# A change to a kernel

A Trainium2 kernel in Tile for eight cores. Each change is traced through the code before it is run; then its result is given, and at the end why.

## The reference

~~~python
import jax, jax.numpy as jnp
from jax import lax
import numpy as np
D_MODEL = 1024
BATCH = 1
SEQ = 256
DEPTH = 2
CHUNK = 64
D_MIX = D_MODEL
POOL_WINDOWS = (2, 4, 8, 16)
N_POOL_GROUPS = len(POOL_WINDOWS)
D_POOL = D_MIX // 4
POOL_GC = D_POOL // N_POOL_GROUPS
D_SGU = D_MIX // 2
SGU_HEADS = 4
SGU_HD = D_SGU // SGU_HEADS
SGU_BLOCK = 128
D_CONV = D_MIX - D_POOL - D_SGU
CONV_W = 3
D_IN = D_POOL + 2 * D_SGU + 3 * D_CONV
SPLITS = (D_POOL, D_POOL + D_SGU, D_POOL + 2 * D_SGU, D_POOL + 2 * D_SGU + D_CONV, D_POOL + 2 * D_SGU + 2 * D_CONV)
D_FF = (7 * D_MODEL) // 2
N_EXPERTS = 8
TOP_K = 2
N_DENSE = (DEPTH + 1) // 2
N_MOE = DEPTH // 2
EPS = 1e-6
kernel_name = "hybrid_pool_sgu_shortconv_moe"
def rmsnorm(x, g):
    xf = x.astype(jnp.float32)
    y = xf * lax.rsqrt(jnp.mean(xf * xf, axis=-1, keepdims=True) + EPS)
    return (y * g.astype(jnp.float32)).astype(x.dtype)
def layernorm(x, g, b):
    xf = x.astype(jnp.float32)
    mu = jnp.mean(xf, axis=-1, keepdims=True)
    var = jnp.mean(jnp.square(xf - mu), axis=-1, keepdims=True)
    y = (xf - mu) * lax.rsqrt(var + EPS)
    return (y * g.astype(jnp.float32) + b.astype(jnp.float32)).astype(x.dtype)
def swiglu(h, w_gate, w_up, w_down):
    return (jax.nn.silu(h @ w_gate) * (h @ w_up)) @ w_down
def pool_mixer(a, pool_w, pool_scale):
    bsz, seq, _ = a.shape
    af = a.astype(jnp.float32).reshape(bsz, seq, N_POOL_GROUPS, POOL_GC)
    cs = jnp.cumsum(af, axis=1)
    pos = jnp.arange(seq)
    outs = []
    for g, w in enumerate(POOL_WINDOWS):
        c = cs[:, :, g]
        c_prev = jnp.pad(c, ((0, 0), (w, 0), (0, 0)))[:, :seq]
        count = jnp.minimum(pos + 1, w).astype(jnp.float32)[None, :, None]
        outs.append((c - c_prev) / count - af[:, :, g])
    d = jnp.stack(outs, axis=2).astype(a.dtype)
    y = jnp.einsum("bsgc,gcd->bsgd", d, pool_w)
    return y.reshape(bsz, seq, D_POOL) * pool_scale
def sgu_mixer(u, v, ln_g, ln_b, w_s, b_s):
    bsz, seq, _ = u.shape
    n_blk = seq // SGU_BLOCK
    vn = layernorm(v, ln_g, ln_b).reshape(bsz, n_blk, SGU_BLOCK, SGU_HEADS, SGU_HD)
    cid = jnp.arange(SGU_BLOCK) // CHUNK
    mask = (cid[:, None] >= cid[None, :]).astype(w_s.dtype)
    mixed = jnp.einsum("hij,bnjhc->bnihc", w_s * mask, vn) + b_s.T[None, None, :, :, None]
    return u * mixed.reshape(bsz, seq, D_SGU)
def short_conv_mixer(gb, gc, xc, conv_w):
    z = gc * xc
    zc = lax.conv_general_dilated(
        z, conv_w[:, None, :], window_strides=(1,), padding=[(CONV_W - 1, 0)],
        dimension_numbers=("NWC", "WIO", "NWC"), feature_group_count=D_CONV)
    return gb * zc
def token_mixer(h, w_in, pool_w, pool_scale, sgu_ln_g, sgu_ln_b, sgu_w, sgu_b, conv_w, group_g, w_out):
    p = h @ w_in
    a, u, v, gb, gc, xc = jnp.split(p, list(SPLITS), axis=-1)
    y_a = pool_mixer(a, pool_w, pool_scale)
    y_b = sgu_mixer(u, v, sgu_ln_g, sgu_ln_b, sgu_w, sgu_b)
    y_c = short_conv_mixer(gb, gc, xc, conv_w)
    y = jnp.concatenate([
        rmsnorm(y_a, group_g[:D_POOL]),
        rmsnorm(y_b, group_g[D_POOL:D_POOL + D_SGU]),
        rmsnorm(y_c, group_g[D_POOL + D_SGU:]),
    ], axis=-1)
    return y @ w_out
def moe_ffn(h, router_w, router_b, w_gate, w_up, w_down):
    bsz, seq, d = h.shape
    t = h.reshape(bsz * seq, d)
    logits = t.astype(jnp.float32) @ router_w.astype(jnp.float32) + router_b.astype(jnp.float32)
    top_v, top_i = lax.top_k(logits, TOP_K)
    gates = jax.nn.softmax(top_v, axis=-1)
    combine = jnp.sum(jax.nn.one_hot(top_i, N_EXPERTS, dtype=jnp.float32) * gates[..., None], axis=1)
    out = jnp.zeros((bsz * seq, d), jnp.float32)
    for e in range(N_EXPERTS):
        y_e = swiglu(t, w_gate[e], w_up[e], w_down[e])
        out = out + combine[:, e:e + 1] * y_e.astype(jnp.float32)
    return out.astype(h.dtype).reshape(bsz, seq, d)
def setup_float32(seed: int = 0) -> dict:
    key = jax.random.key(0)
    ks = jax.random.split(key, 24)
    def nrm(k, shape, scale):
        return jax.random.normal(k, shape, jnp.float32) * scale
    return {
        "x": nrm(ks[0], (BATCH, SEQ, D_MODEL), 1.0),
        "norm1_g": 1.0 + nrm(ks[1], (DEPTH, D_MODEL), 0.05),
        "w_in": nrm(ks[2], (DEPTH, D_MODEL, D_IN), D_MODEL ** -0.5),
        "pool_w": nrm(ks[3], (DEPTH, N_POOL_GROUPS, POOL_GC, POOL_GC), POOL_GC ** -0.5),
        "pool_scale": 1.0 + nrm(ks[4], (DEPTH, D_POOL), 0.1),
        "sgu_ln_g": 1.0 + nrm(ks[5], (DEPTH, D_SGU), 0.05),
        "sgu_ln_b": nrm(ks[6], (DEPTH, D_SGU), 0.02),
        "sgu_w": nrm(ks[7], (DEPTH, SGU_HEADS, SGU_BLOCK, SGU_BLOCK), SGU_BLOCK ** -0.5),
        "sgu_b": 1.0 + nrm(ks[8], (DEPTH, SGU_HEADS, SGU_BLOCK), 0.05),
        "conv_w": nrm(ks[9], (DEPTH, CONV_W, D_CONV), CONV_W ** -0.5),
        "group_g": 1.0 + nrm(ks[10], (DEPTH, D_MIX), 0.05),
        "w_out": nrm(ks[11], (DEPTH, D_MIX, D_MODEL), D_MIX ** -0.5),
        "norm2_g": 1.0 + nrm(ks[12], (DEPTH, D_MODEL), 0.05),
        "ffn_w_gate": nrm(ks[13], (N_DENSE, D_MODEL, D_FF), D_MODEL ** -0.5),
        "ffn_w_up": nrm(ks[14], (N_DENSE, D_MODEL, D_FF), D_MODEL ** -0.5),
        "ffn_w_down": nrm(ks[15], (N_DENSE, D_FF, D_MODEL), D_FF ** -0.5),
        "router_w": nrm(ks[16], (N_MOE, D_MODEL, N_EXPERTS), D_MODEL ** -0.5),
        "router_b": nrm(ks[17], (N_MOE, N_EXPERTS), 0.01),
        "moe_w_gate": nrm(ks[18], (N_MOE, N_EXPERTS, D_MODEL, D_FF), D_MODEL ** -0.5),
        "moe_w_up": nrm(ks[19], (N_MOE, N_EXPERTS, D_MODEL, D_FF), D_MODEL ** -0.5),
        "moe_w_down": nrm(ks[20], (N_MOE, N_EXPERTS, D_FF, D_MODEL), D_FF ** -0.5),
        "final_g": 1.0 + nrm(ks[21], (D_MODEL,), 0.05),
    }
def reference_float32(x, norm1_g, w_in, pool_w, pool_scale, sgu_ln_g, sgu_ln_b, sgu_w, sgu_b, conv_w,
              group_g, w_out, norm2_g, ffn_w_gate, ffn_w_up, ffn_w_down, router_w, router_b,
              moe_w_gate, moe_w_up, moe_w_down, final_g):
    for l in range(DEPTH):
        h = rmsnorm(x, norm1_g[l])
        x = x + token_mixer(h, w_in[l], pool_w[l], pool_scale[l], sgu_ln_g[l], sgu_ln_b[l],
                            sgu_w[l], sgu_b[l], conv_w[l], group_g[l], w_out[l])
        h = rmsnorm(x, norm2_g[l])
        j = l // 2
        if l % 2 == 0:
            x = x + swiglu(h, ffn_w_gate[j], ffn_w_up[j], ffn_w_down[j])
        else:
            x = x + moe_ffn(h, router_w[j], router_b[j], moe_w_gate[j], moe_w_up[j], moe_w_down[j])
    return rmsnorm(x, final_g)
_drawn_inputs = setup_float32
def setup_float32(seed=0):
    import zlib
    import numpy as np
    out = dict(_drawn_inputs(seed))
    spreads = {}
    factors = {'sgu_ln_b': 3.386, 'router_b': 4.577}
    for name, (base, spread) in spreads.items():
        noise = np.random.default_rng([zlib.crc32(name.encode()), seed]).standard_normal(out[name].shape)
        drawn = base * np.exp(spread * noise) if base else spread * noise
        out[name] = __import__('jax').numpy.asarray(drawn.astype(out[name].dtype))
    for name, factor in factors.items():
        out[name] = (out[name] * factor).astype(out[name].dtype)
    return out
def setup_inputs():
    return {k: jnp.asarray(v).astype(jnp.bfloat16) for k, v in setup_float32(0).items()}
def reference(**inputs):
    out = reference_float32(**{k: v.astype(jnp.float32) for k, v in inputs.items()})
    return jax.tree.map(lambda v: v.astype(jnp.bfloat16), out)
~~~

## The kernel

This version passes the check below. Parts that the changes do not touch are left out, as marked.

~~~python
import contextlib
import numpy as np
import ml_dtypes
import concourse.bass as bass
from concourse import mybir
G = [list(range(8))]
BF = mybir.dt.bfloat16
F32 = mybir.dt.float32
U32 = mybir.dt.uint32
AF = mybir.ActivationFunctionType
OP = mybir.AluOpType
EPS = 1e-6
CAP = 88
DEPTH = 3
DEEP = 6
FINE = 6
C8 = ("core_a", "core_b", "hbm")
C4 = ("core_a", "core_b")
def input_shard_spec():
    return {
        "pool_w": (None, C4, None, "hbm"),
        "pool_scale": (None, C8),
# ... lines 23 to 27 left out
        "w_out": (None, None, C8),
        "norm2_g": (None, C8),
        "final_g": (C8,),
        "ffn_w_gate": (None, None, C8),
        "ffn_w_up": (None, None, C8),
        "ffn_w_down": (None, C8, None),
        "router_w": (None, C8, None),
        "moe_w_gate": (None, C8, None, None),
        "moe_w_up": (None, C8, None, None),
        "moe_w_down": (None, C8, None, None),
    }
def _tables():
    bf = ml_dtypes.bfloat16
    ident = np.eye(128, dtype=np.float32)
    ustrict = np.triu(np.ones((128, 128), np.float32), 1)
    ones = np.ones((128, 128), np.float32)
    ind3 = np.zeros((128, 4), np.float32)
    ind3[0:64, 0] = 1
    ind3[64:96, 1] = 1
    ind3[96:128, 2] = 1
    ind24 = np.zeros((128, 128), np.float32)
    n = [512.0, 256.0, 256.0]
    grp = [0] * 64 + [1] * 32 + [2] * 32
    for r in range(8):
        for p in range(128):
            ind24[r * 3 + grp[p], p] = 1.0 / n[grp[p]]
    ind8 = np.zeros((128, 128), np.float32)
    ind8[0:8, :] = 1.0 / 1024
    iota = np.tile(np.arange(CAP, dtype=np.float32)[None], (128, 1))
    cb = np.concatenate([ident, ustrict, ones, ind3, ind24, ind8, iota], axis=1).astype(bf)
    band = np.zeros((8, 256, 256), np.float32)
    for c in range(8):
        w = 2 ** (c // 2 + 1)
        for i in range(256):
            lo = max(0, i - w + 1)
            band[c, lo:i + 1, i] = 1.0 / (i + 1 - lo)
            band[c, i, i] -= 1.0
    bp = np.zeros((8, 128, 514), np.float32)
    bp[:, :, 0:512] = band.reshape(8, 2, 128, 256).transpose(0, 2, 1, 3).reshape(8, 128, 512)
    bp[:, :, 512:514] = np.arange(8, dtype=np.float32)[:, None, None]
    return cb, bp.astype(bf)
def kernel(tc, ins, outs):
    nc = tc.nc
    out = outs[0]
    cb_np, bp_np = _tables()
    cb_d = nc.inline_tensor(cb_np, name="tab_cb")
    bp_d = nc.inline_tensor(bp_np, name="tab_bp")
    pid = nc.partition_id()
    NCH = 7
    FC = 512
    NCB = 644 + CAP
    NR = (256 + CAP - 1) // CAP - 1
    state = {"bulk": [], "depth": DEPTH}
    def bulk(o, s):
        d = nc.sync.dma_start(out=o, in_=s)
        if len(state["bulk"]) >= state["depth"]:
            tc.add_manual_dep(d.ins, state["bulk"][-state["depth"]].ins.name,
                              mybir.DependencyInfo(mybir.DependencyClass.Sync, mybir.DependencyReason.DATA),
                              reason="pace")
        state["bulk"].append(d)
    with contextlib.ExitStack() as es:
        P = es.enter_context(tc.sbuf_pool(name="persist", bufs=1))
        PS = es.enter_context(tc.psum_pool(name="pps", bufs=1))
        cnt = [0]
        def ps(shape, dt=F32, tag="ps"):
            cnt[0] += 1
            return PS.tile(shape, dt, name=f"ps{cnt[0]}", tag=tag, bufs=4)
        def pt_(shape, dt, name):
            return P.tile(shape, dt, name=name)
        wg = [pt_([128, 8, FC], BF, f"wg{i}") for i in range(5)]
        wu = [pt_([128, 8, FC], BF, f"wu{i}") for i in range(5)]
        wgu5 = pt_([128, 2, 8, FC], BF, "wgu5")
        wg.append(wgu5[:, 0])
        wu.append(wgu5[:, 1])
        wd = [pt_([128, 4, 1024], BF, f"wd{i}") for i in range(6)]
        def load_chunk(i, gu=True, dn=True, fine=False):
            st = 1 if fine else 2
            for (t, src) in ((wg[i], "moe_w_gate"), (wu[i], "moe_w_up")) if gu else ():
                v = ins[src][0, 0].rearrange("(k p) f -> p k f", p=128)
                for k in range(0, 8, st):
                    bulk(t[:, k:k + st, :], v[:, k:k + st, i * FC:(i + 1) * FC])
            if not dn:
                return
            v = ins["moe_w_down"][0, 0].rearrange("(k p) f -> p k f", p=128)
            for k in range(4):
                for c in range(0, 1024, 512 * st):
                    bulk(wd[i][:, k, c:c + 512 * st], v[:, i * 4 + k, c:c + 512 * st])
        def carve(t, off, shape):
            n = int(np.prod(shape[1:]))
            v = t[:].rearrange("p a b -> p (a b)")[0:shape[0], off:off + n]
            if len(shape) == 3:
                v = v.rearrange("p (a b) -> p a b", a=shape[1])
            return v
        cb = pt_([128, 128], BF, "cb")
        cx = pt_([128, NCB - 128], BF, "cx")
        ident, ustrict, ones, ind3 = cb[:, 0:128], cx[:, 0:128], cx[:, 128:256], cx[:, 256:259]
        fi = pt_([128, 256 + CAP], F32, "fi")
        ind24, ind8, iota = fi[:, 0:128], fi[:, 128:256], fi[:, 256:256 + CAP]
        identf = pt_([128, 128], F32, "identf")
        bandt = pt_([128, 514], BF, "bandt")
        band = bandt[:, 0:512].rearrange("p (t i) -> p t i", t=2)
        pidt = pt_([128, 1], F32, "pidt")
        fgb = pt_([128, 128], BF, "fgb")
        rbb = pt_([128, 8], BF, "rbb")
        rw = pt_([128, 8], BF, "rw")
        icol = pt_([128, 1], BF, "icol")
        epst = pt_([128, 1], F32, "epst")
        warm = pt_([128, 1], F32, "warm")
        bufA = pt_([128, 8, 256], BF, "bufA")
        bufBt = pt_([128, 2048], BF, "bufB")
        bufB = bufBt[:, 0:2048].rearrange("p (r f) -> p r f", r=8)
        fin = [bufBt[:, t * 1024:(t + 1) * 1024].rearrange("p (r f) -> p r f", r=8) for t in range(2)]
        finss = pt_([128, 8, 2], F32, "finss")
        yrv = pt_([CAP, 8, 128], BF, "yrv")
        po = pt_([128, 8, 2, 128], BF, "po")
        lgr = pt_([128, 8, 2, 9], F32, "lgr")
        x3p = pt_([128, 256], F32, "x3p")
        R4 = "p r (t f) -> p r t f"
        yag = [bufA[:], bufA[:]]
# ... lines 147 to 153 left out
        S = pre.__enter__()
        def sb(shape, dt, name, tag=None):
            return S.tile(shape, dt, name=name, tag=tag or name)
        W = [carve(wg[4], 0, [128, 8, 320]), carve(wd[4], 0, [128, 8, 320])]
        wo = [carve(wg[4], 2560, [128, 8, 128]), carve(wd[4], 2560, [128, 8, 128])]
        xt = carve(wu[4], 0, [128, 2, 1024])
        xT0 = carve(wu[4], 2048, [128, 8, 256])
        ffw = wgu5[:].rearrange("p a k f -> p (a k f)").rearrange("p (k f) -> p k f", k=8)
        fd = carve(wd[5], 0, [128, 4, 1024])
        rows = sb([40, 128], BF, "rows")
        nc.vector.memset(rows[:], 0.0)
        rowsg = sb([8, 128], BF, "rowsg")
        def load_win(l):
            w = ins["w_in"][l].rearrange("(k p) c -> p k c", p=128)
            nc.sync.dma_start(out=W[l][:, :, 160:224], in_=w[:, :, bass.ds(pid * 64 + 768, 64)])
            nc.sync.dma_start(out=W[l][:, :, 224:288], in_=w[:, :, bass.ds((pid // 2) * 64, 64)])
            nc.sync.dma_start(out=W[l][:, :, 96:128], in_=w[:, :, bass.ds(pid * 32 + 1536, 32)])
            nc.sync.dma_start(out=W[l][:, :, 128:160], in_=w[:, :, bass.ds(pid * 32 + 1792, 32)])
            nc.sync.dma_start(out=W[l][:, :, 64:96], in_=w[:, :, bass.ds(pid * 32 + 1280, 32)])
            nc.sync.dma_start(out=W[l][:, :, 0:64], in_=w[:, :, bass.ds(pid * 64 + 256, 64)])
        def load_wo(l):
            w = ins["w_out"][l]
            nc.sync.dma_start(out=wo[l][0:64, :, :], in_=w[256:768, :].rearrange("(r p) c -> p r c", p=64))
            nc.sync.dma_start(out=wo[l][64:96, :, :], in_=w[0:256, :].rearrange("(r p) c -> p r c", p=32))
            nc.sync.dma_start(out=wo[l][96:128, :, :], in_=w[768:1024, :].rearrange("(r p) c -> p r c", p=32))
        sguw = sb([128, 2, 128], BF, "sguw")
        lnb = sb([128, 2, 64], BF, "lnb")
        lng = sb([128, 2, 64], BF, "lng")
        sgub = sb([1, 2, 128], BF, "sgub")
        poolw = sb([64, 2, 32], BF, "poolw")
        xv = ins["x"][0].rearrange("(t p) d -> p t d", p=128)
        nc.scalar.dma_start(out=rowsg[:], in_=ins["norm1_g"][0].rearrange("(k p) -> k p", p=128))
        nc.scalar.dma_start(out=cb[:], in_=cb_d[:, 0:128])
        nc.sync.dma_start(out=xt[:, 0, :], in_=xv[:, 0, :])
        nc.scalar.dma_start(out=xt[:, 1, :], in_=xv[:, 1, :])
        load_win(0)
        nc.sync.dma_start(out=cx[:], in_=cb_d[:, 128:NCB])
        nc.sync.dma_start(out=bandt[:], in_=bp_d[bass.ds(pid, 1), :, :].rearrange("o p i -> p (o i)"))
        nc.gpsimd.dma_start(out=rows[13:15, 64:96], in_=ins["pool_scale"][:, :])
        nc.gpsimd.dma_start(out=rows[15:21, 64:96], in_=ins["conv_w"][:, :, :].rearrange("l w c -> (l w) c"))
        nc.gpsimd.dma_start(out=rows[10:12, :], in_=ins["norm2_g"][:, :])
        nc.gpsimd.dma_start(out=poolw[:], in_=ins["pool_w"].rearrange("l g c d -> c (l g) d"))
        nc.gpsimd.dma_start(out=sguw[:], in_=ins["sgu_w"].rearrange("l h i j -> i (l h) j"))
        nc.gpsimd.dma_start(out=lng[:], in_=ins["sgu_ln_g"][:, :].partition_broadcast(128))
        nc.gpsimd.dma_start(out=lnb[:], in_=ins["sgu_ln_b"][:, :].partition_broadcast(128))
        nc.gpsimd.dma_start(out=sgub[:], in_=ins["sgu_b"].rearrange("l h j -> h l j"))
        gg_ = ins["group_g"]
        nc.sync.dma_start(out=rows[8:10, 0:64], in_=gg_[:, bass.ds(pid * 64 + 256, 64)])
        nc.sync.dma_start(out=rows[8:10, 64:128].rearrange("l (a c) -> l a c", a=2), in_=gg_[:, :].rearrange("l (a c) -> l a c", a=4)[:, 0:4:3, bass.ds(pid * 32, 32)])
        nc.sync.dma_start(out=rows[12:13, :], in_=ins["norm1_g"][1:2, bass.ds(pid * 128, 128)])
        load_wo(0)
        vg = ins["ffn_w_gate"][0].rearrange("(k p) f -> p k f", p=128)
        vu = ins["ffn_w_up"][0].rearrange("(k p) f -> p k f", p=128)
        for k in range(0, 8, 2):
            bulk(ffw[:, k:k + 2, 0:448], vg[:, k:k + 2, :])
            bulk(ffw[:, k:k + 2, 512:896], vu[:, k:k + 2, 0:384])
        bulk(ffw[:, :, 448:512], vu[:, :, 384:448])
        for k in range(3):
            bulk(fd[:, k, :], ins["ffn_w_down"][0, k * 128:(k + 1) * 128, :])
        bulk(fd[0:64, 3, :], ins["ffn_w_down"][0, 384:448, :])
        load_win(1)
        load_wo(1)
        nc.gpsimd.dma_start(out=fgb[:], in_=ins["final_g"][:].partition_broadcast(128))
        nc.gpsimd.dma_start(out=rbb[:], in_=ins["router_b"][0].partition_broadcast(128))
        nc.gpsimd.dma_start(out=rw[:], in_=ins["router_w"][0])
        state["depth"] = FINE
        for i in range(4):
            load_chunk(i, fine=True)
        vst = [sb([128, 8, 2, 6], F32, f"vst{l}") for l in range(2)]
        yss = [sb([24, 256], F32, f"yss{l}") for l in range(2)]
        xss = [sb([8, 256], F32, f"xss{i}") for i in range(2)]
        nc.vector.memset(icol[:], 1.0 / 1024)
        nc.vector.memset(epst[:], EPS)
        es.callback(lambda: coll.__exit__(None, None, None))
        shared = [t[:] for t in vst + yss + xss + [bufA, bufBt, yrv, lgr, finss]]
        coll = tc.collective(replica_groups=G, shared_outs=shared, sems=18)
        cc = coll.__enter__()
        semi = iter(cc.sems)
        def bcast(dst, src, pat, kind="repeat", sem=None):
            s = sem if sem is not None else next(semi)
            inc = cc.remote_dma_broadcast_einops(dst, src, remote_sem=s, **{kind: pat})
            cc.wait_inc(s, inc, acquire=[dst])
        def dep(a, b):
            tc.add_manual_dep(a.ins, b.ins.name, mybir.DependencyInfo(mybir.DependencyClass.NoSync, mybir.DependencyReason.SCHED_ONLY), reason="table order")
        def in_order(mark):
            last = {}
            for i in nc.cur_bb.bb.instructions[mark:]:
                if i.engine not in (mybir.EngineType.PE, mybir.EngineType.DVE, mybir.EngineType.Activation):
                    continue
                if i.engine in last:
                    tc.add_manual_dep(i, last[i.engine].name, mybir.DependencyInfo(mybir.DependencyClass.NoSync, mybir.DependencyReason.SCHED_ONLY), reason="program order")
                last[i.engine] = i
        tab = {"use": [], "ld": None}
        def A(*a, **k):
            i = nc.scalar.activation(*a, **k)
            if tab["ld"] is not None:
                dep(i, tab["ld"])
            tab["use"].append(i)
            return i
        def table(name):
            ld = nc.scalar.preload_act_table_set(name)
            for u in tab["use"]:
                dep(ld, u)
            tab["use"] = []
            tab["ld"] = ld
        RSQ = "abs_reciprocal_sqrt_and_small"
        SILU = "silu_and_others"
        table(RSQ)
        def rsqrt(dst, src):
            return A(dst, src, AF.Abs_reciprocal_sqrt, bias=epst[0:src.shape[0], 0:1])
        def scratch():
            cnt[0] += 1
            return ps([128, 256], tag="pd")
        kw = [None]
        def keepwarm(n, src, lhs=None):
            for _ in range(n):
                m = nc.tensor.matmul(kw[0][:, 0:src.shape[-1]], cb[0:src.shape[0], 0:128] if lhs is None else lhs, src, start=True, stop=True)
            return m
        wz = sb([128, 256], BF, "wz", tag="t3")
        nc.vector.memset(wz[:], 0.0)
        kw[0] = scratch()
        mark = len(nc.cur_bb.bb.instructions)
        keepwarm(12, wz[:], wz[:, 0:128])
        ss0 = sb([128, 2], F32, "ss0")
        r0 = sb([128, 2], F32, "r0")
        junk = po[:].rearrange("p r t f -> p (r t f)")[:, 0:1024]
        ptg = ps([128, 8], BF)
        nc.tensor.transpose(ptg[:], rowsg[:], ident[0:8, 0:8])
        cols1 = sb([128, 8], F32, "cols1")
        nc.vector.tensor_copy(cols1[:], ptg[:])
        cols = sb([128, 40], F32, "cols")
        gs = [cols[:, 10:11], cols[:, 11:12], cols[:, 12:13]]
        nc.gpsimd.tensor_copy(fi[:], cx[:, 260:260 + 256 + CAP])
        nc.gpsimd.tensor_copy(identf[:], ident)
        nc.gpsimd.tensor_copy(pidt[:], bandt[:, 512:513])
        dg = sb([128, 2, 128], F32, "dg", tag="t1")
        onesf = sb([128, 128], F32, "onesf", tag="t2")
        nc.gpsimd.memset(onesf[:], 1.0)
        rb0 = sb([128, 256], F32, "rb0")
        ms0 = sb([128, 2], F32, "ms0")
        dgw = sb([128, 6, 32], BF, "dgw")
        xres = sb([128, 256], F32, "xres0")
        ptx = ps([128, 2, 128], BF)
        def square(t):
            nc.scalar.activation(junk, xt[:, t, :], AF.Square, scale=1.0 / 32, accum_out=ss0[:, t:t + 1])
        def feed(k):
            pt = ps([128, 2, 128], BF)
            for t in range(2):
                nc.tensor.transpose(pt[:, t, :], xt[:, t, k * 128:(k + 1) * 128], ident)
            if k == 0:
                square(0)
            if k in (0, 2, 4, 5, 7):
                nc.vector.tensor_scalar(out=xT0[:, k, :], in0=pt[:].rearrange("p t f -> p (t f)"), scalar1=cols1[:, k:k + 1], scalar2=None, op0=OP.mult)
            else:
                nc.scalar.activation(xT0[:, k, :], pt[:].rearrange("p t f -> p (t f)"), AF.Copy, scale=cols1[:, k:k + 1])
            if k == 7:
                square(1)
                rsqrt(r0[:], ss0[:])
        def norm0():
            for t in range(2):
                nc.vector.tensor_scalar(out=dg[:, t, :], in0=ident, scalar1=r0[:, t:t + 1], scalar2=None, op0=OP.mult)
            nc.vector.tensor_tensor(out=ms0[:], in0=r0[:], in1=r0[:], op=OP.mult)
            return r0, ms0, rb0
        def between0():
            pb0 = ps([128, 256])
            for t in range(2):
                nc.tensor.matmul(pb0[:, t * 128:(t + 1) * 128], onesf[:], dg[:, t, :], start=True, stop=True)
            nc.vector.tensor_copy(rb0[:], pb0[:])
            ptr = ps([128, 40], BF)
            nc.tensor.transpose(ptr[:], rows[:], ident[0:40, 0:40])
            nc.vector.tensor_copy(cols[:], ptr[:])
            nc.gpsimd.tensor_tensor(out=dgw[64:96, :, :], in0=ident[64:96, 64:96].unsqueeze(1).broadcast_to([32, 6, 32]), in1=cols[64:96, 15:21].unsqueeze(2).broadcast_to([32, 6, 32]), op=OP.mult)
        WT = []
        def prep(l):
            pt = ps([128, 128], BF)
            nc.tensor.transpose(pt[:], sguw[:, l, :], ident)
            wt = sb([128, 128], BF, f"wt{l}")
            nc.vector.memset(wt[64:128, 0:64], 0.0)
            nc.scalar.copy(wt[0:64, :], pt[0:64, :])
            nc.scalar.copy(wt[64:128, 64:128], pt[64:128, 64:128])
            WT.append(wt)
        def mixer(l, xT, norm, xres, feed=None, between=None):
            pav_ = ps([128, 2, 128], tag="pd")
            pav = [pav_[:, t, :] for t in range(2)]
            def av(k):
                for t in range(2):
                    nc.tensor.matmul(pav[t], xT[:, k, t * 128:(t + 1) * 128], W[l][:, k, 160:288], start=(k == 0 and t == 0), stop=(k == 7 and t == 1))
# ... lines 341 to 363 left out
            def xc_():
                nc.vector.tensor_tensor(out=xc[96:128, :], in0=pT2[96:128, :], in1=rbc[96:128, :], op=OP.mult)
# ... lines 366 to 368 left out
            for t in range(2):
                nc.tensor.matmul(pd[:], atok[:, t, :], band[:, t, :], start=(t == 0), stop=(t == 1))
            dT = sb([64, 256], BF, f"dT{l}", tag="dT")
            if l == 0:
                prep(0)
                for t in range(2):
                    nc.tensor.transpose(ptx[:, t, :], xt[:, t, bass.ds(pid * 128, 128)], ident)
            nc.scalar.copy(dT[:], pd[:])
            pm = ps([64, 256])
            for t in range(2):
                hm = pm[:, t * 128:(t + 1) * 128]
                nc.tensor.matmul(hm, lnb[:, l, :], WT[l][:], start=(t == 0), stop=False)
                nc.tensor.matmul(hm, ones[0:1, 0:64], sgub[:, l, :], start=False, stop=False)
            pp = ps([128, 256])
            nc.tensor.matmul(pp[64:96, :], poolw[:, l, :], dT[:], start=True, stop=True)
            keepwarm(5, xT[:, 7, :])
            mv = sb([128, 2, 2], F32, f"mv{l}", tag="mv")
# ... lines 386 to 394 left out
            for t in range(2):
                nc.vector.scalar_tensor_tensor(out=vb[:, t, :], in0=pav[t][:, 0:64], scalar=mv[:, t, 0:1], in1=lng[:, l, :], op0=OP.subtract, op1=OP.mult)
            for t in range(2):
                nc.vector.tensor_scalar(out=wtr[:, t, :], in0=WT[l][:], scalar1=rv[:, t:t + 1], scalar2=rtok[:, t:t + 1], op0=OP.mult, op1=OP.mult)
# ... lines 399 to 439 left out
        def gather_x(i, xn, gcol):
# ... lines 441 to 453 left out
            def norm():
# ... lines 455 to 468 left out
                rsqrt(rb[:], pb[:])
                return rt, mt, rb
            return norm, xs
        x1 = mixer(0, xT0, norm0, xres, feed, between0)
        state["depth"] = DEEP
# ... lines 474 to 477 left out
        def ffn_down(f):
            n = 128 if f < 3 else 64
            for m in range(8):
                nc.tensor.matmul(pdn[m // 2][:, m % 2, :], fd[0:n, f, m * 128:(m + 1) * 128], act[0:n, f, :], start=(f == 0 and m % 2 == 0), stop=(f == 3 and m % 2 == 1))
# ... lines 482 to 517 left out
        psum_r = ps([128, 256])
        nc.tensor.matmul(psum_r[:], identf[:], x1s[:], start=True, stop=False)
        for r in range(8):
            nc.tensor.matmul(psum_r[:], ident, far[:, r, :], start=False, stop=(r == 7))
        norm2, x2s = gather_x(1, psum_r, gs[2])
        x3 = mixer(1, xag[1], norm2, x2s)
# ... lines 524 to 530 left out
        for t in range(2):
            nc.tensor.matmul(pl[:, t, 0:8], xb[:, t * 128:(t + 1) * 128], rw[:], start=True, stop=True)
        for t in range(2):
            nc.tensor.matmul(pl[:, t, 8:9], sq[:, t * 128:(t + 1) * 128], icol[:], start=True, stop=True)
        for t in range(2):
            nc.tensor.transpose(pt[:, t, :], xb[:, t * 128:(t + 1) * 128], ident)
        ls = sb([128, 2, 9], F32, "ls")
        nc.vector.tensor_copy(ls[:], pl[:])
# ... lines 539 to 546 left out
        def pf(shape, name, dt=F32):
            return pt_(shape, dt, name)
        lsum = pf([128, 2, 9], "lsum")
        nc.vector.tensor_reduce(out=lsum[:], in_=lgr[:].rearrange("p r t f -> p t f r"), axis=mybir.AxisListType.X, op=OP.add)
        rt = pf([128, 2], "rt")
        rsqrt(rt[:], lsum[:, :, 8])
        table(SILU)
        lg = pf([128, 2, 8], "lg")
        m8 = pf([128, 2, 8], "m8")
        mi = pf([128, 2, 8], "mi", U32)
        for t in range(2):
            nc.vector.scalar_tensor_tensor(out=lg[:, t, :], in0=lsum[:, t, 0:8], scalar=rt[:, t:t + 1], in1=rbb[:], op0=OP.mult, op1=OP.add)
            nc.vector.max(out=m8[:, t, :], in_=lg[:, t, :])
            nc.vector.max_index(out=mi[:, t, :], in_max=m8[:, t, :], in_values=lg[:, t, :])
        sel = pf([128, 2, 2], "sel")
        nc.vector.tensor_scalar(out=sel[:], in0=mi[:, :, 0:2], scalar1=pidt[:], scalar2=None, op0=OP.is_equal)
        mkb = pf([128, 2], "mkb", BF)
        nc.vector.tensor_tensor(out=mkb[:], in0=sel[:, :, 0], in1=sel[:, :, 1], op=OP.add)
        ppos = ps([128, 2])
        nc.tensor.matmul(ppos[:, 0:1], ustrict, mkb[:, 0:1], start=True, stop=True)
        nc.tensor.matmul(ppos[:, 1:2], ones, mkb[:, 0:1], start=True, stop=False)
        nc.tensor.matmul(ppos[:, 1:2], ustrict, mkb[:, 1:2], start=False, stop=True)
        mr = pf([128, 2], "mr")
        nc.vector.tensor_tensor(out=mr[:], in0=mkb[:], in1=rt[:], op=OP.mult)
        pos = pf([128, 2], "pos")
        pos_i = nc.vector.tensor_copy(pos[:], ppos[:])
        gate = pf([128, 2, 2], "gate")
        wt_ = pf([128, 2], "wt_")
        cnti = pf([128, 1], "cnti", mybir.dt.int32)
        def gates(after):
            for j in range(2):
                dep(nc.vector.tensor_tensor(out=gate[:, :, j], in0=m8[:, :, j], in1=m8[:, :, 1 - j], op=OP.subtract), after)
            A(gate[:], gate[:], AF.Tanh, scale=0.5)
            nc.vector.tensor_scalar(out=gate[:], in0=gate[:], scalar1=0.5, scalar2=0.5, op0=OP.mult, op1=OP.add)
            wown = pf([128, 2, 2], "wown")
            nc.vector.tensor_tensor(out=wown[:], in0=gate[:], in1=sel[:], op=OP.mult)
            nc.vector.tensor_tensor(out=wt_[:], in0=wown[:, :, 0], in1=wown[:, :, 1], op=OP.add)
        def all_experts():
            mif = pf([128, 2, 2], "mif")
            nc.vector.tensor_copy(mif[:], mi[:, :, 0:2])
            oh = pf([128, 2, 2, 8], "oh")
            ohw = pf([128, 2, 2, 8], "ohw")
            for j in range(2):
                for t in range(2):
                    nc.vector.tensor_scalar(out=oh[:, j, t, :], in0=iota[:, 0:8], scalar1=mif[:, t, j:j + 1], scalar2=None, op0=OP.is_equal)
                    nc.vector.tensor_scalar(out=ohw[:, j, t, :], in0=oh[:, j, t, :], scalar1=gate[:, t, j:j + 1], scalar2=None, op0=OP.mult)
            mk8 = pf([128, 2, 8], "mk8", BF)
            nc.vector.tensor_tensor(out=mk8[:], in0=oh[:, 0], in1=oh[:, 1], op=OP.add)
            nc.vector.tensor_tensor(out=wt8[:], in0=ohw[:, 0], in1=ohw[:, 1], op=OP.add)
            return mk8
        def positions(mk8):
            pp8 = ps([128, 3, 8])
            nc.tensor.matmul(pp8[:, 0, :], ustrict, mk8[:, 0, :], start=True, stop=True)
            nc.tensor.matmul(pp8[:, 1, :], ones, mk8[:, 0, :], start=True, stop=False)
            nc.tensor.matmul(pp8[:, 1, :], ustrict, mk8[:, 1, :], start=False, stop=True)
            for t in range(2):
                nc.tensor.matmul(pp8[:, 2, :], ones, mk8[:, t, :], start=(t == 0), stop=(t == 1))
            nc.vector.tensor_copy(pos8[:], pp8[:, 0:2, :])
            mx = pf([128, 1], "mx")
            nc.vector.tensor_reduce(out=mx[:], in_=pp8[:, 2, :], axis=mybir.AxisListType.X, op=OP.max)
            nc.vector.tensor_copy(cnti[:], mx[:])
        pos8 = pf([128, 2, 8], "pos8")
        wt8 = pf([128, 2, 8], "wt8")
        nc.gpsimd.memset(po[:], 0.0)
        pre.__exit__(None, None, None)
        L = es.enter_context(tc.sbuf_pool(name="late", bufs=1, reuse_waits="tile"))
        wg.append(L.tile([128, 8, FC], BF, name="wg6"))
        wu.append(L.tile([128, 8, FC], BF, name="wu6"))
        wd.append(L.tile([128, 4, 1024], BF, name="wd6"))
        load_chunk(6)
        M = L
        last_sg = [None]
        sw8T = M.tile([CAP, 8, 2, 128], BF, name="sw8T")
        def select(tag, after=None):
            ssel = M.tile([128, 2, CAP], BF, name="ssel" + tag, tag="ssel", bufs=1)
            for t in range(2):
                ss_i = nc.vector.tensor_scalar(out=ssel[:, t, :], in0=iota, scalar1=pos[:, t:t + 1], scalar2=mr[:, t:t + 1], op0=OP.is_equal, op1=OP.mult)
            hsel = M.tile([128, 8, CAP], BF, name="hsel" + tag, tag="hsel", bufs=1)
            for q in range(2):
                pgt = ps([128, 4, CAP])
                for kk in range(4):
                    for t in range(2):
                        nc.tensor.matmul(pgt[:, kk, :], htok[:, q * 4 + kk, t, :], ssel[:, t, :], start=(t == 0), stop=(t == 1))
# ... lines 630 to 633 left out
            if after is not None:
                after(ss_i)
            return hsel
        def hidden(i, hsel):
            pg = ps([128, 4, CAP])
            pu = ps([128, 4, CAP])
            for f in range(4):
                for k in range(8):
                    nc.tensor.matmul(pg[:, f, :], wg[i][:, k, f * 128:(f + 1) * 128], hsel[:, k, :], start=(k == 0), stop=(k == 7))
            for f in range(4):
                for k in range(8):
                    nc.tensor.matmul(pu[:, f, :], wu[i][:, k, f * 128:(f + 1) * 128], hsel[:, k, :], start=(k == 0), stop=(k == 7))
            sg = M.tile([128, 4, CAP], BF, name="sg", bufs=2)
            last_sg[0] = A(sg[:], pg[:], AF.Silu)
            a = M.tile([128, 4, CAP], BF, name="a", bufs=2)
            for hh in range(2):
                nc.vector.tensor_tensor(out=a[:, hh * 2:hh * 2 + 2, :], in0=sg[:, hh * 2:hh * 2 + 2, :], in1=pu[:, hh * 2:hh * 2 + 2, :], op=OP.mult)
            return a
        def down(i, a, py, first, last):
            for f in range(4):
                for m in range(8):
                    nc.tensor.matmul(py[m // 4][:, m % 4, :], wd[i][:, f, m * 128:(m + 1) * 128], a[:, f, :],
                                     start=(first and f == 0 and m % 4 == 0), stop=(last and f == 3 and m % 4 == 3))
        def y_copy(tag, py):
            yT_ = M.tile([128, 8, CAP], BF, name="yT" + tag, tag="yT", bufs=1)
            nc.vector.tensor_copy(yT_[:, 0:4, :], py[0][:])
            nc.scalar.copy(yT_[:, 4:8, :], py[1][:])
            return yT_
        def swt_of(e):
            swt = M.tile([128, 2, CAP], BF, name="swt", bufs=2)
            for t in range(2):
                nc.vector.tensor_scalar(out=swt[:, t, :], in0=iota, scalar1=pos8[:, t, e:e + 1], scalar2=wt8[:, t, e:e + 1], op0=OP.is_equal, op1=OP.mult)
            return swt
        def combine_weights(e, swt):
            pst = ps([CAP, 2, 128], BF)
            for t in range(2):
                nc.tensor.transpose(pst[:, t, :], swt[:, t, :], ident)
            nc.scalar.copy(sw8T[:, e], pst[:])
        hsel = select("", gates)
        def overflow_round():
            nc.vector.tensor_scalar(out=pos[:, 0:2], in0=pos[:, 0:2], scalar1=-float(CAP), scalar2=None, op0=OP.add)
            hso = select("o")
            swt = M.tile([128, 2, CAP], BF, name="swto", tag="swt", bufs=2)
            for t in range(2):
                nc.vector.tensor_scalar(out=swt[:, t, :], in0=iota, scalar1=pos[:, t:t + 1], scalar2=wt_[:, t:t + 1], op0=OP.is_equal, op1=OP.mult)
            pst = ps([CAP, 2, 128], BF)
            for t in range(2):
                nc.tensor.transpose(pst[:, t, :], swt[:, t, :], ident)
            swT = M.tile([CAP, 2, 128], BF, name="swT", bufs=1)
            nc.vector.tensor_copy(swT[:], pst[:])
            pyo = [ps([128, 4, CAP], tag="pd") for h in range(2)]
            for i in range(NCH):
                down(i, hidden(i, hso), pyo, i == 0, i == NCH - 1)
            yTo = y_copy("o", pyo)
            ybo = M.tile([CAP, 1024], BF, name="ybo", bufs=1)
            for h in range(2):
                pyt = ps([CAP, 512], BF)
                for m in range(4):
                    nc.tensor.transpose(pyt[:, m * 128:(m + 1) * 128], yTo[:, h * 4 + m, :], ident)
                nc.scalar.copy(ybo[:, h * 512:(h + 1) * 512], pyt[:])
            for h in range(2):
                for t in range(2):
                    pc = ps([128, 4, 128])
                    nc.tensor.matmul(pc[:].rearrange("p a b -> p (a b)"), swT[:, t, :], ybo[:, h * 512:(h + 1) * 512], start=True, stop=True)
                    dst = po[:, h * 4:(h + 1) * 4, t, :]
                    nc.vector.tensor_tensor(out=dst, in0=dst, in1=pc[:], op=OP.add)
        mark = len(nc.cur_bb.bb.instructions)
        py = None
        acts = {}
        for i in range(NCH - 1):
# ... lines 704 to 707 left out
            if i == 0:
                positions(mk8)
                py = [ps([128, 4, CAP], tag="pd") for h in range(2)]
            else:
                down(i - 1, acts[i - 1], py, i == 1, False)
# ... lines 713 to 726 left out
        yb = M.tile([CAP, 1024], BF, name="yb", bufs=1)
# ... lines 728 to 731 left out
        def tail(dense):
# ... lines 733 to 742 left out
            x4g = [M.tile([128, 128], BF, name=f"x4g{t}", tag=f"x4g{t}", bufs=1) for t in range(2)]
            j4 = M.tile([128, 2, 128], F32, name="j4", tag="j4", bufs=1)
            ss4 = M.tile([128, 2], F32, name="ss4", tag="ss4", bufs=1)
# ... lines 746 to 755 left out
            fs_ = M.tile([128, 2], F32, name="fs_", tag="fs_", bufs=1)
# ... lines 757 to 772 left out
~~~

## The check

Each version is built for the chip and then run in the instruction-level simulator with its race detector on. The run must end, and the outputs must be finite and agree with the reference within bounds. A version can fail by a data race, a semaphore race, a deadlock, NaN or inf, wrong values, a read of memory that it has not written, or a refusal by the build. The simulator fills memory that was never written with NaN and refuses most reads of bytes that still belong to an earlier tile. Tile gives a tile its slot at its first write; tiles of one tag take their slots in the order in which the code first writes them, while other ready work may be reordered; a deadlock over slots is found when the kernel is built.

## Change 1, to the kernel above

~~~diff
--- before.py
+++ after.py
@@ -37,45 +37,27 @@
         "moe_w_down": (None, C8, None, None),
     }
 def _tables():
-    bf = ml_dtypes.bfloat16
-    ident = np.eye(128, dtype=np.float32)
-    ustrict = np.triu(np.ones((128, 128), np.float32), 1)
-    ones = np.ones((128, 128), np.float32)
-    ind3 = np.zeros((128, 4), np.float32)
-    ind3[0:64, 0] = 1
-    ind3[64:96, 1] = 1
-    ind3[96:128, 2] = 1
-    ind24 = np.zeros((128, 128), np.float32)
+    ind24 = np.zeros((24, 128), np.float32)
     n = [512.0, 256.0, 256.0]
     grp = [0] * 64 + [1] * 32 + [2] * 32
     for r in range(8):
         for p in range(128):
             ind24[r * 3 + grp[p], p] = 1.0 / n[grp[p]]
-    ind8 = np.zeros((128, 128), np.float32)
-    ind8[0:8, :] = 1.0 / 1024
-    iota = np.tile(np.arange(CAP, dtype=np.float32)[None], (128, 1))
-    cb = np.concatenate([ident, ustrict, ones, ind3, ind24, ind8, iota], axis=1).astype(bf)
-    band = np.zeros((8, 256, 256), np.float32)
+    per = np.zeros((8, 20), np.float32)
     for c in range(8):
         w = 2 ** (c // 2 + 1)
-        for i in range(256):
-            lo = max(0, i - w + 1)
-            band[c, lo:i + 1, i] = 1.0 / (i + 1 - lo)
-            band[c, i, i] -= 1.0
-    bp = np.zeros((8, 128, 514), np.float32)
-    bp[:, :, 0:512] = band.reshape(8, 2, 128, 256).transpose(0, 2, 1, 3).reshape(8, 128, 512)
-    bp[:, :, 512:514] = np.arange(8, dtype=np.float32)[:, None, None]
-    return cb, bp.astype(bf)
+        per[c, 0:3] = [c, w, 1.0 / w]
+        per[c, 3:19] = 1.0 / np.minimum(np.arange(16) + 1, w)
+    return ind24, per
 def kernel(tc, ins, outs):
     nc = tc.nc
     out = outs[0]
-    cb_np, bp_np = _tables()
-    cb_d = nc.inline_tensor(cb_np, name="tab_cb")
-    bp_d = nc.inline_tensor(bp_np, name="tab_bp")
+    ind24_np, per_np = _tables()
+    ind24_d = nc.inline_tensor(ind24_np, name="tab_ind24")
+    per_d = nc.inline_tensor(per_np, name="tab_per")
     pid = nc.partition_id()
     NCH = 7
     FC = 512
-    NCB = 644 + CAP
     NR = (256 + CAP - 1) // CAP - 1
     state = {"bulk": [], "depth": DEPTH}
     def bulk(o, s):
@@ -119,14 +101,18 @@
                 v = v.rearrange("p (a b) -> p a b", a=shape[1])
             return v
         cb = pt_([128, 128], BF, "cb")
-        cx = pt_([128, NCB - 128], BF, "cx")
-        ident, ustrict, ones, ind3 = cb[:, 0:128], cx[:, 0:128], cx[:, 128:256], cx[:, 256:259]
-        fi = pt_([128, 256 + CAP], F32, "fi")
-        ind24, ind8, iota = fi[:, 0:128], fi[:, 128:256], fi[:, 256:256 + CAP]
+        ident = cb[:]
+        ustrict = pt_([128, 128], BF, "ustrict")[:]
+        ones = pt_([128, 128], BF, "ones")[:]
+        ind3 = pt_([128, 3], BF, "ind3")[:]
+        ind24 = pt_([24, 128], F32, "ind24")[:]
+        ind8 = pt_([8, 128], F32, "ind8")[:]
+        iota = pt_([128, CAP], F32, "iota")[:]
         identf = pt_([128, 128], F32, "identf")
-        bandt = pt_([128, 514], BF, "bandt")
-        band = bandt[:, 0:512].rearrange("p (t i) -> p t i", t=2)
-        pidt = pt_([128, 1], F32, "pidt")
+        bandt = pt_([128, 512], BF, "bandt")
+        band = bandt[:].rearrange("p (t i) -> p t i", t=2)
+        per = pt_([128, 20], F32, "per")
+        pidt = per[:, 0:1]
         fgb = pt_([128, 128], BF, "fgb")
         rbb = pt_([128, 8], BF, "rbb")
         rw = pt_([128, 8], BF, "rw")
@@ -183,12 +169,13 @@
         poolw = sb([64, 2, 32], BF, "poolw")
         xv = ins["x"][0].rearrange("(t p) d -> p t d", p=128)
         nc.scalar.dma_start(out=rowsg[:], in_=ins["norm1_g"][0].rearrange("(k p) -> k p", p=128))
-        nc.scalar.dma_start(out=cb[:], in_=cb_d[:, 0:128])
+        nc.gpsimd.memset(ones, 1.0)
+        nc.gpsimd.affine_select(ident, ones, [[1, 128]], OP.is_equal, 0.0, base=0, channel_multiplier=-1)
         nc.sync.dma_start(out=xt[:, 0, :], in_=xv[:, 0, :])
+        nc.sync.dma_start(out=per[:], in_=per_d[bass.ds(pid, 1), :].rearrange("o f -> (o f)").partition_broadcast(128))
         nc.scalar.dma_start(out=xt[:, 1, :], in_=xv[:, 1, :])
         load_win(0)
-        nc.sync.dma_start(out=cx[:], in_=cb_d[:, 128:NCB])
-        nc.sync.dma_start(out=bandt[:], in_=bp_d[bass.ds(pid, 1), :, :].rearrange("o p i -> p (o i)"))
+        nc.scalar.dma_start(out=ind24, in_=ind24_d[:, :])
         nc.gpsimd.dma_start(out=rows[13:15, 64:96], in_=ins["pool_scale"][:, :])
         nc.gpsimd.dma_start(out=rows[15:21, 64:96], in_=ins["conv_w"][:, :, :].rearrange("l w c -> (l w) c"))
         nc.gpsimd.dma_start(out=rows[10:12, :], in_=ins["norm2_g"][:, :])
@@ -213,7 +200,6 @@
         bulk(fd[0:64, 3, :], ins["ffn_w_down"][0, 384:448, :])
         load_win(1)
         load_wo(1)
-        nc.gpsimd.dma_start(out=fgb[:], in_=ins["final_g"][:].partition_broadcast(128))
         nc.gpsimd.dma_start(out=rbb[:], in_=ins["router_b"][0].partition_broadcast(128))
         nc.gpsimd.dma_start(out=rw[:], in_=ins["router_w"][0])
         state["depth"] = FINE
@@ -283,9 +269,21 @@
         nc.vector.tensor_copy(cols1[:], ptg[:])
         cols = sb([128, 40], F32, "cols")
         gs = [cols[:, 10:11], cols[:, 11:12], cols[:, 12:13]]
-        nc.gpsimd.tensor_copy(fi[:], cx[:, 260:260 + 256 + CAP])
-        nc.gpsimd.tensor_copy(identf[:], ident)
-        nc.gpsimd.tensor_copy(pidt[:], bandt[:, 512:513])
+        nc.gpsimd.memset(ind8, 1.0 / 1024)
+        nc.gpsimd.memset(ind3, 0.0)
+        for g, (a, b) in enumerate(((0, 64), (64, 96), (96, 128))):
+            nc.gpsimd.memset(ind3[a:b, g:g + 1], 1.0)
+        lag = carve(wg[0], 0, [128, 1024]).bitcast(F32).rearrange("p (t i) -> p t i", t=2)
+        nc.gpsimd.iota(lag, [[-128, 2], [1, 256]], base=0, channel_multiplier=-1, allow_small_or_imprecise_dtypes=True)
+        nc.gpsimd.tensor_scalar(out=band, in0=lag, scalar1=per[:, 1:2], scalar2=per[:, 2:3], op0=OP.is_lt, op1=OP.mult)
+        nc.gpsimd.tensor_scalar(out=band[:, 0, 0:16], in0=lag[:, 0, 0:16], scalar1=per[:, 1:2], scalar2=None, op0=OP.is_lt)
+        nc.gpsimd.tensor_tensor(out=band[:, 0, 0:16], in0=band[:, 0, 0:16], in1=per[:, 3:19], op=OP.mult)
+        nc.gpsimd.affine_select(band, band, [[-128, 2], [1, 256]], OP.is_ge, 0.0, base=0, channel_multiplier=-1)
+        for t in range(2):
+            nc.gpsimd.tensor_tensor(out=band[:, t, t * 128:(t + 1) * 128], in0=band[:, t, t * 128:(t + 1) * 128], in1=ident, op=OP.subtract)
+        nc.gpsimd.affine_select(identf[:], ones, [[1, 128]], OP.is_equal, 0.0, base=0, channel_multiplier=-1)
+        nc.gpsimd.affine_select(ustrict, ones, [[1, 128]], OP.is_gt, 0.0, base=0, channel_multiplier=-1)
+        nc.gpsimd.iota(iota, [[1, CAP]], base=0, channel_multiplier=0, allow_small_or_imprecise_dtypes=True)
         dg = sb([128, 2, 128], F32, "dg", tag="t1")
         onesf = sb([128, 128], F32, "onesf", tag="t2")
         nc.gpsimd.memset(onesf[:], 1.0)
@@ -559,7 +557,7 @@
             nc.vector.max(out=m8[:, t, :], in_=lg[:, t, :])
             nc.vector.max_index(out=mi[:, t, :], in_max=m8[:, t, :], in_values=lg[:, t, :])
         sel = pf([128, 2, 2], "sel")
-        nc.vector.tensor_scalar(out=sel[:], in0=mi[:, :, 0:2], scalar1=pidt[:], scalar2=None, op0=OP.is_equal)
+        nc.vector.tensor_scalar(out=sel[:], in0=mi[:, :, 0:2], scalar1=pidt, scalar2=None, op0=OP.is_equal)
         mkb = pf([128, 2], "mkb", BF)
         nc.vector.tensor_tensor(out=mkb[:], in0=sel[:, :, 0], in1=sel[:, :, 1], op=OP.add)
         ppos = ps([128, 2])
@@ -614,6 +612,7 @@
         wu.append(L.tile([128, 8, FC], BF, name="wu6"))
         wd.append(L.tile([128, 4, 1024], BF, name="wd6"))
         load_chunk(6)
+        nc.sync.dma_start(out=fgb[:], in_=ins["final_g"][:].partition_broadcast(128))
         M = L
         last_sg = [None]
         sw8T = M.tile([CAP, 8, 2, 128], BF, name="sw8T")
~~~

### Trace

1. The diff in order.
 - `_tables` now builds `ind24` as (24,128) fp32 and `per` as (8,20) fp32.
 - `tab_cb` and `tab_bp` give way to `tab_ind24` and `tab_per`; `NCB` goes.
 - `cx` and `fi` are split into tiles `ustrict`, `ones`, `ind3`, `ind24`, `ind8`, `iota`; `bandt` is 512 wide; `pidt` is `per[:, 0:1]`.
 - `ones` and `ident` are made on GpSimd; `per` arrives by the sync queue, `ind24` by the scalar queue.
 - The `fgb` load moves behind `load_chunk(6)`, on sync.
 - `ind8`, `ind3`, `band`, `identf`, `ustrict` and `iota` are built on GpSimd, with scratch `lag` carved out of `wg[0]`.
 - `sel` takes `pidt` without `[:]`.

2. Who writes each new name before its first read? `memset(ones, 1.0)` precedes `affine_select(ident, ones, ...)`. The condition is column minus partition equal to 0, so `ident` is the identity. The first printed read is `transpose(ptg[:], rowsg[:], ident[0:8, 0:8])`, later in the code. `keepwarm(12, wz[:], wz[:, 0:128])` passes its own lhs and does not read `cb`. Tile orders the GpSimd write before the PE read across engines. `identf` repeats the same condition in fp32. `ustrict` keeps 1 where column > partition, which equals `np.triu(..., 1)`. These bytes are written under the right names.

3. Do the smaller shapes fit their uses? `yss` has 24 rows and `xss` has 8, so contractions against `ind24` and `ind8` have 24 and 8 partitions to cover. The reading lines lie in parts of `mixer` and `gather_x` that are left out, so the exact slices cannot be checked. Old `ind3` was `cx[:, 256:259]`, three columns; the new tile has three columns, zeroed and then set to 1 for partitions 0 to 63, 64 to 95 and 96 to 127. These match the old values. `ind8` holds 1/1024 in eight rows, as before. `iota` has multiplier 0 over partitions and counts 0 to 87, matching `CAP` = 88.

4. `per`: the source row for core c is [c, w, 1/w, sixteen reciprocals of counts, 0], broadcast to 128 partitions as [128,20]. `scalar1=pidt` is a [128,1] fp32 operand holding c. The old path held c in bf16 and copied it to fp32; both are exact for 0 to 7. `pidt` is already an AP, so dropping `[:]` leaves the same operand.

5. Is `band` the right matrix? The iota gives lag = i - p - 128t. First trip, t=0, p=0, i=0: lag 0. Middle, t=0, p=100, i=103: lag 3. Last, t=1, p=127, i=255: lag 0. With core 2, w=4: `is_lt` 4 then times 1/4 gives 0.25 for lag under 4, negatives included. Columns 0 to 15 of t=0 are redone as 1 times `per[:, 3+i]`, which is 1/min(i+1,w). `affine_select(... is_ge ...)` zeroes negative lags. Finally `ident` is subtracted at columns t*128 to t*128+127, the diagonal. The reference band has 1/(i+1-lo) for lags 0 to w-1, minus 1 on the diagonal. The values agree; only a second bf16 rounding such as 1/3 then minus 1 is added, a small error. All operands are SBUF, so the Trainium skill's rule in "GPSIMD Engine Reference" that GpSimd has no PSUM access is kept.

6. GpSimd neighbours: `band` is written, rewritten and read in place by consecutive Pool instructions. Each element keeps its partition, and `ident`, `per` and `lag` are read in the same partition that is written. So no core reads a partition belonging to another, and Tile adds its own waits in any case.

7. Whose bytes is `lag`? `carve(wg[0], 0, [128, 1024])` takes 1024 bf16 elements per partition, 2048 bytes. Bitcast to fp32 gives 512 elements, shaped (2,256); the shape is consistent. In `wg[0]`, of shape [128, 8, 512], elements 0 to 1023 are k=0 and k=1 in full. Is `wg[0]` free at this point in the program?

8. The loads of `wg[0]`: `for i in range(4): load_chunk(i, fine=True)` stands before `coll = tc.collective(...)`, hence before `nc.gpsimd.iota(lag, ...)`. With i=0 and st=1 the loop issues `bulk(t[:, k:k + st, :], v[:, k:k + st, 0:512])` for k=0, 1, ..., 7 into `wg[0]`. Trips k=0 and k=1 write exactly the bytes of `lag`. The order of the code is therefore weights first, lag second. Tile sees a write after write on the same tile and makes the iota wait for those two transfers. The wait protects the order written, and that order makes lag the last value.

9. Is the chunk loaded again? Chunk 6 is loaded by `load_chunk(6)`. Chunks 4 and 5 hold setup data in carved space and must be filled later, in lines left out. The diff touches no left-out line to add a reload of chunk 0, and the previous version had already loaded chunk 0 in full at `range(4)`. No printed line restores k=0 and k=1 of `wg[0]`.

10. Who reads them? `hidden(0, hsel)` issues `matmul(pg[:, f, :], wg[i][:, k, f * 128:(f + 1) * 128], hsel[:, k, :], ...)` for k=0 to 7. For k=0 and 1 the stationary operand is lag read as bf16 pairs. An integer up to 255 in magnitude in fp32 has a zero low half and an upper half that is the same number in bf16. So weights alternate 0 and integers between -255 and 255, where the real ones have a spread of about 1/32. At k=0, elements 0 to 511 are lag[t=0, i=0..255]; at k=1 they are lag[t=1]. Every core's expert gate projection for its first 512 hidden columns is wrong by thousands. None of these patterns is NaN or inf, and `AF.Silu` of large finite numbers stays finite. The products go through `down` into the expert output, then into the final result.

11. Could the new wait make a cycle? The iota waits for bulk transfers of chunk 0. Those sit on the sync queue behind `load_win`, `load_wo` and the ffn loads, paced only by earlier bulks. The printed destinations are setup space with no earlier reader, so none of them waits for `band`. The pool mixer merely starts later. No deadlock follows; the accesses are all through tile APs, so no unordered pair shows either.

12. The moved `fgb` load is on sync after chunk 6, its destination is a persist tile of its own, the dtype is bf16 on both sides, and the only reader would be in the left-out part of `tail`. Its transfer is ordered before that read by Tile. Space shrinks on the whole: `cx` and `fi` of 128 partitions are replaced by similar or smaller tiles, and 2 KiB of scratch is borrowed.

13. Weighing: one fault is certain on every schedule, the overwriting of `wg[0]` k=0 and 1 after the expert weights have landed. It is correctly ordered, initialised and in bounds, so the forecast is that the run ends with finite outputs far from the reference.

Verdict before the run: it gives wrong values (chance of passing: 4 in 100).

### Result

The version gave wrong values.

~~~text
AssertionError: relative error 1.286802e+00 > 2e-2
assert 1.2868024116833094 < 0.02
~~~

## Trying a fix

Steps 7 to 10 found it: `lag` overwrites k=0 and 1 of `wg[0]` after `load_chunk(0)`, which fits the error of 1.286802 against 0.02. The scratch needs 2048 bytes holding nothing live; `po` elements 1024 to 2047 supply them beside `junk`, before `memset(po[:], 0.0)`.

~~~diff
--- before.py
+++ after.py
@@ -274,5 +274,5 @@
         for g, (a, b) in enumerate(((0, 64), (64, 96), (96, 128))):
             nc.gpsimd.memset(ind3[a:b, g:g + 1], 1.0)
-        lag = carve(wg[0], 0, [128, 1024]).bitcast(F32).rearrange("p (t i) -> p t i", t=2)
+        lag = po[:].rearrange("p r t f -> p (r t f)")[:, 1024:2048].bitcast(F32).rearrange("p (t i) -> p t i", t=2)
         nc.gpsimd.iota(lag, [[-128, 2], [1, 256]], base=0, channel_multiplier=-1, allow_small_or_imprecise_dtypes=True)
         nc.gpsimd.tensor_scalar(out=band, in0=lag, scalar1=per[:, 1:2], scalar2=per[:, 2:3], op0=OP.is_lt, op1=OP.mult)
~~~

The expert weights stay as loaded, and 1024 bf16 elements still hold 512 fp32 lags. `junk` ends at element 1023, and `po` is cleared before the printed accumulation reads it. No space is added. A left-out use of `po` is a small risk, as later uses are ordered after the band. A hidden second fault in the Pool-built tables or the moved `fgb` load remains possible but less likely. Chance of passing: 88 in 100.

The patched version passed the check.

The pass bears out that `lag` in `wg[0]` was the fault, and that the Pool-built tables and the moved `fgb` load hold in the simulator; the patched version was not run on a chip. The patch cures the fault and keeps the whole change. Whether a left-out line uses elements 1024 to 2047 of `po` in between is not shown; as later uses are ordered after the band, the pass fits either case.

## Why change 1 failed

The deciding rule is one of code order: scratch on bytes that a load fills must be dead before the load, or be first written after the last read of the loaded data, because Tile keeps overlapping accesses in code order. Here `lag` is written between the load and the reads in `hidden`. The kernel before the change had no `lag`; `band` came by DMA from a table. A chip would be harmed too, because Tile's semaphores enforce the same order there; that was not run.

The trace in hindsight. The forecast was right. Steps 7 to 10 decided it: the two blocks, the code order, the missing reload and the reader in `hidden` all hold on recount.

One claim in step 10 is false: "Every core's expert gate projection for its first 512 hidden columns is wrong by thousands". Only the 256 odd columns receive integers. The 256 even ones get weight 0 in two of eight k blocks, so they merely lose those terms. Both halves are wrong, but not by the same amount.

Step 9 leans partly on left-out lines for the absence of a reload of chunk 0; the pass after a patch that only moved `lag` bears it out. Step 3 left the slices of `ind24` and `ind8` open; the patched version keeps those shapes, which settles them for the simulator.

To carry over. When a change carves scratch out of a weight tile, find the load and the reads of those bytes in code order. Check that every use of the scratch stands before the load, or after the last read of what it loaded, since Tile's dependency tracking preserves a wrong order faithfully.
